# A change to a kernel

A Trainium2 kernel in raw Bass. Each change is traced through the code before it is run; then its result is given, and at the end why.

## The inputs

From the reference program:

~~~python
D_MODEL = 2048
BATCH = 1
SEQ = 256
DEPTH = 2
GRID_W = 64
CTX_LEN = 256
EPS = 1e-6
NA_HEADS = 16
NA_HEAD_DIM = 128
NA_WIDTH = NA_HEADS * NA_HEAD_DIM
NA_KH = 8
NA_KW = 16
SSD_HEAD_DIM = 64
SSD_WIDTH = D_MODEL
SSD_HEADS = SSD_WIDTH // SSD_HEAD_DIM
SSD_GROUPS = 8
SSD_HPG = SSD_HEADS // SSD_GROUPS
SSD_STATE = 128
SSD_CONV = 5
SSD_CHUNK = 128
SSD_XBC = SSD_WIDTH + 2 * SSD_GROUPS * SSD_STATE
SC_WIDTH = D_MODEL
SC_CONV = 3
MIX_WIDTH = NA_WIDTH + SSD_WIDTH
COL_Q = 0
COL_GATE_A = COL_Q + NA_WIDTH
COL_Z = COL_GATE_A + NA_WIDTH
COL_K = COL_Z + SSD_WIDTH
COL_V = COL_K + NA_WIDTH
COL_XBC = COL_V + NA_WIDTH
COL_DT = COL_XBC + SSD_XBC
EVEN_IN = COL_DT + 2 * SSD_HEADS
ODD_IN = 4 * SC_WIDTH
N_EVEN = (DEPTH + 1) // 2
N_ODD = DEPTH // 2
DEPTH_2 = 1
CHUNK = 64
Q_BLOCK = 128
HEAD_DIM = 128
D_MIX = D_MODEL
D_SB = D_MIX // 2
D_CH = D_MIX - D_SB
N_HEADS_SB = D_SB // HEAD_DIM
N_HEADS_CH = D_CH // HEAD_DIM
LEFT_CHUNKS = 8
BAND = LEFT_CHUNKS + 1
REL_CLIP = 256
def setup_inputs(seed=0):
    out = dict(first_inputs(seed))
    for name, value in second_inputs(seed + 1).items():
        if name != "x":
            out[name + "_2"] = value
    return out
def setup_inputs(seed=0):
    import zlib
    import numpy as np
    out = dict(_drawn_inputs(seed))
    spreads = {}
    factors = {'ctx': 2.874,
     'ssd_conv_b': 7.522,
     'ssd_d': 7.229,
     'ssd_norm_g': 4.451,
     'q_norm_g': 8.0,
     'k_norm_g': 8.0,
     'na_rpb': 8.0,
     'norm_g_2': 6.776,
     'q_norm_g_2': 8.0,
     'k_norm_g_2': 8.0,
     'rel_bias_2': 8.0}
    for name, (base, spread) in spreads.items():
        noise = np.random.default_rng([zlib.crc32(name.encode()), seed]).standard_normal(out[name].shape)
        drawn = base * np.exp(spread * noise) if base else spread * noise
        out[name] = jnp.asarray(drawn.astype(out[name].dtype))
    for name, factor in factors.items():
        out[name] = (out[name] * factor).astype(out[name].dtype)
    return out
~~~

## The kernel

This version passes the check below. Parts that the changes do not touch are left out, as marked.

~~~python
from contextlib import ExitStack
import concourse.bass as bass
import numpy as np
from concourse import mybir
F32 = mybir.dt.float32
ALU = mybir.AluOpType
ACT = mybir.ActivationFunctionType
AX = mybir.AxisListType
ds = bass.ds
P = 128
D = 2048
DC = D // P
T = 256
# ... lines 14 to 46 left out
N_CONSTS = _at
# ... lines 48 to 83 left out
def program(nc, ctx, ins, out, scratch, x_scratch, y_scratch, f_scratch, z_scratch):
    def sb(name, *shape):
        return ctx.enter_context(nc.sbuf_tensor(name, [P, *shape], F32))
    def sem(name):
        return ctx.enter_context(nc.semaphore(name))
    w = [sb(f"w{s}", DC, TILE) for s in range(SLOTS)]
    cst = sb("cst", N_CONSTS)
# ... lines 91 to 115 left out
    bank = [ctx.enter_context(nc.psum_tensor(f"bank{i}", [P, 512], F32)) for i in range(6)]
    wide = ctx.enter_context(nc.psum_tensor("wide", [P, 1024], F32))
    def const(name):
        a, n = CONSTS[name]
        return cst[:, a:a + n]
# ... lines 121 to 123 left out
    IDENT, ANTI, ONES, BIG_GE = const("ident"), const("anti"), const("ones"), const("big_ge")
# ... lines 125 to 201 left out
    q2raw, k2raw, q2, k2, znegs = (L(2, T) for _ in range(5))
# ... lines 203 to 207 left out
    zabs, zlog, stay, prob2 = (L(3 * P) for _ in range(4))
# ... lines 209 to 237 left out
    b, g, before = 0, 0, None
    for ph in PHASES:
        BANKS[ph[0]], GROUPS[ph[0]], EARLIER[ph[0]] = b, g, before
        b, g, before = b + ph[1] * ph[2], g + ph[1], ph
    PHASE = {ph[0]: ph for ph in PHASES}
# ... lines 243 to 286 left out
    def banks_of(phase, s):
        if early_phase(phase):
            return ((bank[0], bank[1]), (bank[3], bank[4]))[s % 2]
        return ((bank[0], bank[1]), (bank[2], wide[:, 512:1024]))[(s + (phase == "out2")) % 2]
    def emptied(phase, i, s):
        return BANKS[phase] + i * PHASE[phase][2] + 2 * s + (2 if phase != "out2" else -2)
    def squares_bank(i):
        return wide[:, 0:512] if is_first(i) else bank[4][:, :]
# ... lines 295 to 307 left out
    ada_used, ada_row = sem("ada_used"), sem("ada_row")
# ... lines 309 to 313 left out
    cols_pe, cols_dve, c_exp, c_silu, mod_ready = (
        sem(n) for n in ("cols_pe", "cols_dve", "c_exp", "c_silu", "mod_ready"))
# ... lines 316 to 319 left out
    def names(prefix, *which):
        return [sem(f"{prefix}_{n}") for n in which]
# ... lines 322 to 325 left out
    (s_conv, s_exp, s_silu, s_pads, s_xt, s_xtk, s_xe, s_cb, s_st, s_h, s_dd, s_ed, s_wm, s_yi, s_ys, s_t1, s_yz,
     s_rz, s_yn, s_ft, s_y) = names("ssd", "conv", "exp", "silu", "pads", "xt", "xtk", "xe", "cb", "st", "h", "dd",
# ... lines 328 to 345 left out
    def _(gp):
# ... lines 347 to 370 left out
    def _(sp):
# ... lines 372 to 396 left out
                    sp.dma_start(xrow[:, 2 + tb, :], ins["ctx"][0][tb * P:(tb + 1) * P, :]).then_inc(ctx_in, 16)
        sp.wait_ge(ada_used, 5)
        b, q = EARLY_PE[7]
        sp.dma_start(early(1)[:, 0:2, :], early_columns(b, q, (0, 1))).then_inc(early_half[1], 16)
        sp.dma_start(early(1)[:, 2:4, :], early_columns(b, q, (2, 3))).then_inc(w_loaded[1], 16)
        def slot_free(phase, i, s):
            if isinstance(i, int) and i == 0:
                prev = EARLIER[phase]
                if phase == "ssd":
                    return sp.wait_ge(acc_full, na_filled((39, 37, 38)[s]))
                name, n, per, used = prev
                if phase == "sco":
                    return wide_free(14 + s // 2)
                return sp.wait_ge(acc_full, BANKS[name] + (n - 1) * per + used[s])
            _, _, per, used = PHASE[phase]
            sp.wait_ge(acc_full, BANKS[phase] + (i - 1) * per + used[s])
        def wide_free(d):
            sp.wait_ge(acc_full, BANKS["sc"] + 4 * d + 2)
            sp.wait_ge(t_made, TILES["sc"] + d + 1)
        def na_biases(a):
            at = a * (2 * 465) if isinstance(a, int) else sp.snap(a * (2 * 465))
            wait(sp, na_max, 4 * a)
            for h in range(2):
                for half in range(2):
                    src = bass.AP(ins["na_rpb"].tensor, at + h * 465 + (5 - (1 - half)) * 31 - 48,
                                  [[1, NA_COLS], [31, 6], [1, NA_COLS]])
                    sp.dma_start(hankel[half * 64:half * 64 + 64, h, :, :], src).then_inc(na_hk_in, 16)
        for n in (0, 2, 1, *range(3, 40)):
            if n < 3:
                sp.wait_ge(ada_used, (4, 8, 6)[n])
            else:
                sp.wait_ge(acc_full, na_filled(n - 3))
            at = (COL_Q, COL_GATE, COL_K, COL_V, COL_Z)[n % 5] + (n // 5) * TILE
            if n == 0:
                sp.dma_start(w[0][:, 0:EIGHT, :], w_in[:, 0:EIGHT, at:at + TILE]).then_inc(early_half[0], 16)
                sp.dma_start(w[0][:, EIGHT:DC, :], w_in[:, EIGHT:DC, at:at + TILE]).then_inc(w_loaded[0], 16)
            else:
                load(na_slot(n), w_in[:, :, at:at + TILE])
            if n == 2:
                sp.wait_ge(xt_act, EIGHT)
                sp.dma_start(x_scratch, xT[:, :, :].rearrange("p a b -> p (a b)")).then_inc(x_moved, 16)
            if n % 5 == 1 and n > 5:
                na_biases(n // 5 - 1)
        na_biases(7)
        def ssd(i):
            at = columns(i, COL_X)
            half = [COL_B + i * P, COL_C + i * P] if isinstance(i, int) else [
                sp.snap(i * P + COL_B), sp.snap(i * P + COL_C)]
            if is_first(i):
                sp.wait_ge(acc_full, na_filled(38))
                load(2, w_in[:, :, ds(at, TILE)])
            else:
                slot_free("ssd", i, 0)
                load(0, w_in[:, :, ds(at, TILE)])
            if isinstance(i, int) and i == 1:
                load(2, w_out[0][:, :, TILE:2 * TILE])
            slot_free("ssd", i, 1)
            for n in range(2):
                sp.dma_start(w[1][:, :, n * P:(n + 1) * P], w_in[:, :, ds(half[n], P)]).then_inc(w_loaded[1], 16)
        iterations(sp, 8, ssd)
        def out_proj(i):
            at = [sp.snap(i * (2 * TILE) + n * TILE) if not isinstance(i, int) else (2 * i + n) * TILE for n in range(2)]
            for s in range(SLOTS):
                if is_first(i) and s == 3:
                    sp.wait_ge(s_y, 16)
                else:
                    slot_free("out", i, s)
                if is_first(i) and s == 0:
                    sp.wait_ge(y_saved, 16 * 8)
                    sp.dma_start(yT[:, 0:DC, :].rearrange("p a b -> p (a b)"), y_scratch).then_inc(y_back, 16)
                if not (is_first(i) and s == 2):
                    load(s, w_out[s % 2][:, :, ds(at[s // 2], TILE)])
                if is_first(i) and s == 0:
                    sp.wait_ge(f_saved, 16 * 6)
                    sp.dma_start(yT[:, DC:DC + 12, :].rearrange("p a b -> p (a b)"), f_scratch[:, 0:12 * T]).then_inc(f_back, 16)
                if is_first(i) and s == 1:
                    sp.dma_start(xT[:, :, :].rearrange("p a b -> p (a b)"), x_scratch).then_inc(x_moved, 16)
                if is_first(i) and s == 2:
                    sp.wait_ge(f_saved, 16 * 7)
                    sp.dma_start(yT[:, DC + 12:DC + 14, :].rearrange("p a b -> p (a b)"),
                                 f_scratch[:, 12 * T:14 * T]).then_inc(f_back, 16)
        iterations(sp, 4, out_proj)
        def four(phase, src, starts, step, n, peeled=2):
            def body(i):
                at = [c + i * step if isinstance(i, int) else sp.snap(i * step + c) for c in starts]
                for s in range(SLOTS):
                    slot_free(phase, i, s)
                    load(s, src[:, :, ds(at[s], TILE)])
                    if phase == "out2" and s == 1 and is_first(i):
                        ch_biases(3)
            iterations(sp, n, body, peeled)
        def ch_biases(a):
            at = a * (2 * RELN) if isinstance(a, int) else sp.snap(a * (2 * RELN))
            sp.wait_ge(ch_mask, 1)
            wait(sp, ch_max, 4 * a)
            for h in range(2):
                for half, n in ((0, T), (1, T - 64)):
                    src = bass.AP(ins["rel_rev"].tensor, at + h * RELN + 1 + half * 64, [[1, 64], [1, n]])
                    sp.dma_start(hank2[half * 64:half * 64 + 64, h, 0:n], src).then_inc(ch_hk_in, 16)
        for d in range(16):
            at = (3, 1, 2, 0)[d % 4] * D + (d // 4) * 2 * TILE
            for n in range(2):
                s = 2 * (d % 2) + n
                if d < 2:
                    slot_free("sc", 0, s)
                elif n == 0:
                    wide_free(d - 2)
                load(s, w_sc[:, :, at + n * TILE:at + (n + 1) * TILE])
        four("sco", w_sco, [n * TILE for n in range(4)], 4 * TILE, 2)
        four("sb", w_in2, [n * 1024 for n in (0, 1, 3, 2)], TILE, 4)
        def ch(i):
            at = [4096 + n * 1024 + i * TILE if isinstance(i, int) else sp.snap(i * TILE + (4096 + n * 1024))
                  for n in (0, 1, 3, 2)]
            for s in range(SLOTS):
                slot_free("ch", i, s)
                load(s, w_in2[:, :, ds(at[s], TILE)])
                if s == 1 and not is_first(i):
                    ch_biases(i - 1)
        iterations(sp, 4, ch)
        four("out2", w_out2, [n * TILE for n in range(4)], 4 * TILE, 2)
    @block.tensor
    def _(pe):
        def mm(dst, lhsT, rhs, start=True, stop=True, free=False):
            return nc.tensor.matmul(dst, lhsT, rhs, start=start, stop=stop, skip_group_check=free)
        def tr(dst, src, n=P):
            return nc.tensor.transpose(dst, src, IDENT[0:n, 0:n])
        def loaded(s, phase, i):
            pe.wait_ge(w_loaded[s], loads(s, phase, i))
        def accumulate(phase, n, i):
            k = BANKS[phase] + i * PHASE[phase][2] + n
            wait(pe, acc_free, k - 1)
            return bank[n % 2]
        def featured(dst, s, ch, width, ready=None, chunks=range(DC)):
            for kc in chunks:
                if ready:
                    pe.wait_ge(norm_out, ready(kc))
                last = mm(dst, w[s][:, kc, ch * P:(ch + 1) * P], hT[:, kc, 0:width], kc == 0, kc == DC - 1)
            return last
        def tokened(dst, s, tb, width=TILE, weights=None):
            src = w[s] if weights is None else weights
            for kc in range(DC):
                last = mm(dst, hT[:, kc, tb * P:(tb + 1) * P], src[:, kc, 0:width], kc == 0, kc == DC - 1)
            return last
        pe.wait_ge(c_in, 48)
        tr(bank[2][:, 0:32], crow[0:32, :], 32).then_inc(cols_pe, 1)
        def rows_turned(k):
            pe.wait_ge((x_in, ctx_in)[k], 32)
            for m in range(EIGHT):
                n = EIGHT * k + m
                wait(pe, xt_act, n - 1)
                for c in range(2):
                    for tb in range(2):
# ... lines 549 to 554 stand in the diff
        def norm_halves(n, last):
            pe.wait_ge(norm_sum, n + 1)
            mm(bank[2][:, 0:T], ONES, ssq[:, 0:T], True, False)
            mm(bank[2][:, 0:T], ONES, ssq[:, T:2 * T], False, False)
            pe.wait_ge(norm_sq, 2 + 9 * n)
            mm(bank[2][:, 0:T], ONES, last, False, True).then_inc(norm_mm, 1)
        pe.wait_ge(c_silu, 1)
        pair = sil.rearrange("p (a b) -> p b a", a=2)
        def early_place(b, ch):
            at = (b % 2) * 16 + ch * 2
            return bank[0 if b < 2 else 3][:, at:at + 2]
        def early_tile(t):
            b, q = EARLY_PE[t]
            s = EARLY_SLOT[t]
            if t == 6:
                pe.wait_ge(w_loaded[s], 16)
            else:
                pe.wait_ge(early_half[s], 16 * (1 + EARLY_SLOT[:t].count(s)))
            tile = w[s][:, :, :].rearrange("p a b -> p (a b)").rearrange("p (a b) -> p a b", a=4)
            for kc in range(4):
                if kc == 2 and t != 6:
                    pe.wait_ge(w_loaded[s], 16 * (1 + EARLY_SLOT[:t].count(s)))
                for half in range(2):
                    last = mm(wide[0:2, half * 512:(half + 1) * 512], pair[:, 4 * q + kc, :],
                              tile[:, kc, half * 512:(half + 1) * 512], t in (0, 4) and kc == 0, t in (3, 7) and kc == 3)
            last.then_inc(ada_used, 1)
        def early_turn(n, b):
            pe.wait_ge(ada_row, 2 * n + 2)
            for ch in range(8):
                row = arow[n % 2][:, ch // 2, (ch % 2) * P:(ch % 2 + 1) * P]
                last = tr(early_place(b, ch), row, 2)
            return last
        def early_sums(b, k):
            for ch in range(8):
                last = tr(EARLY_BANKS[k][ch // 4][:, (ch % 4) * P:(ch % 4 + 1) * P], eaccs[b][:, k, ch * P:(ch + 1) * P])
            return last
        rows_turned(0)
        early_tile(0)
        early_tile(1)
        early_tile(2)
        rows_turned(1)
        pe.wait_ge(params_in, 16 * 19)
        for n in range(4):
            last = tr(bank[2][:, n * P:(n + 1) * P], prm[:, n, :])
        last.then_inc(cols_pe, 1)
        early_tile(3)
        early_turn(0, 0)
        early_tile(4)
        pe.wait_ge(early_taken, 4)
        pe.wait_ge(xt_act, DC)
# ... lines 605 to 619 stand in the diff
            for qb in range(2):
                mm(bank[3 + qb][:, :], qhat[:, h, qb * P:(qb + 1) * P], khat[:, h, :]).then_inc(na_sc, 1)
        def na_transposes(a, h):
            pe.wait_ge(na_pn, 4 * a + 2 * h + 2)
            wait(pe, na_pts, 2 * a + h)
            for kb in range(4):
                for qb in range(2):
                    last = tr(wide[:, kb * T + qb * P:kb * T + (qb + 1) * P], prob[:, qb, kb * P:(kb + 1) * P])
            last.then_inc(na_pt, 1)
        def na_values(a, h):
            pe.wait_ge(na_pts, 2 * a + h + 1)
            pe.wait_ge(n_made, 7 * a + 6)
            wait(pe, na_y, 2 * a + h)
            for kb in range(4):
                last = mm(bank[5][:, 0:T], vtok[:, kb, h * P:(h + 1) * P], probT[:, kb, :], kb == 0, kb == 3)
            last.then_inc(na_po, 1)
        def late_folded(a):
            pe.wait_ge(late_added, a + 1)
            mm(bank[3][:, 0:32], FOLD, late_rows).then_inc(late_sum, 1)
        def product(dst, weights, tokens, ready=None, turned=False, chunks=range(EIGHT)):
            for kc in chunks:
                if ready:
                    pe.wait_ge(ready[0], ready[1] + kc + 1)
                a, b = weights[:, kc, :], tokens[:, kc, :]
                last = mm(dst, b if turned else a, a if turned else b, kc == 0, kc == EIGHT - 1)
            return last
        def na_unit(i, u, midway=None):
            j = (0, 1, 2, 2, 3, 3, 4)[u]
            n, k = 5 * i + j, 14 * i + 2 * u
            s, turned = na_slot(n), j > 2
            x, sums = (HC, C_SUM) if u in (3, 5) else (H, X_SUM)
            if n > 0:
                pe.wait_ge(w_loaded[s], 16 * (EARLY[s] + n // 3 + 1))
            a = lambda m: bank[0][:, m * P:(m + 1) * P]
            b = lambda m: bank[1][:, m * P:(m + 1) * P]
            wait(pe, acc_free, k - 1)
            if n == 0:
                pe.wait_ge(early_half[0], 48)
                featured(bank[0][:, 0:T], s, 0, T, lambda kc: kc + 1, range(EIGHT))
                pe.wait_ge(w_loaded[0], 16 * (EARLY[0] + 1))
                featured(bank[0][:, 0:T], s, 0, T, lambda kc: kc + 1, range(EIGHT, DC)).then_inc(acc_full, 1)
                featured(bank[1][:, 0:T], s, 1, T).then_inc(acc_full, 1)
                return
            if i == 0 and u == 3:
                pe.wait_ge(norm_out, 2 * DC)
            product(a(0), quarter(s, 0, 0), x(0, 0), None, turned)
            product(a(1), quarter(s, 1, 0), x(0, 1), None, turned)
            t1, t2, t4 = na_places(n)
            if i == 0:
                pe.wait_ge(s_made, 4 if u < 3 else 8)
            pe.wait_ge(na_t, 3 * n - 2)
            product(a(2), t1, sums[1], None, turned)
            pe.wait_ge(na_t, 3 * n - 1)
            product(a(3), t2, sums[2], None, turned).then_inc(acc_full, 1)
            if midway:
                midway()
            pe.wait_ge(acc_free, k)
            product(b(0), quarter(s, 0, 1), sums[3], None, turned)
            product(b(1), quarter(s, 1, 1), sums[4], None, turned)
            pe.wait_ge(na_t, 3 * n)
            product(b(2), t4, x(1, 1), None, turned).then_inc(acc_full, 1)
        def na_sums(i, n, sq):
            pe.wait_ge(na_sqd, 3 * i + n + 1)
            wait(pe, na_lnfree, 3 * i + n)
            mm(bank[2][:, :], ONES, sq).then_inc(na_ss, 1)
        def na(i):
            first = is_first(i)
            a = i - 1
            na_unit(i, 0)
            if not first:
                na_scores(a, 0)
            na_unit(i, 1)
            if not first:
                na_transposes(a, 0)
                na_scores(a, 1)
            na_sums(i, 0, qsq)
            na_unit(i, 2)
            if not first:
                na_values(a, 0)
                na_transposes(a, 1)
            na_unit(i, 3)
            if not first:
                na_values(a, 1)
                late_folded(a)
            na_unit(i, 4)
            if not first:
                pe.wait_ge(mod_ready, i + 1)
            na_sums(i, 1, ksq[:, 0, :])
            na_unit(i, 5, lambda: na_sums(i, 2, ksq[:, 1, :]))
            na_unit(i, 6)
        for i in range(8):
# ... lines 711 to 722 stand in the diff
            mm(o[:, 0:32], LE, fwd(0))
            mm(o[:, 64:96], LE, fwd(1), True, False)
            mm(o[:, 64:96], ONES, fwd(0), False, True)
            mm(o[:, 96:128], GE, bwd(1))
            mm(o[:, 32:64], GE, bwd(0), True, False)
            mm(o[:, 32:64], ONES, bwd(1), False, True)
            mm(o[:, 192:224], GT, fwd(3))
            mm(o[:, 128:160], GT, fwd(2), True, False)
            mm(o[:, 128:160], ONES, fwd(3), False, True)
            mm(o[:, 160:192], LT, bwd(2))
            mm(o[:, 224:256], LT, bwd(3), True, False)
            mm(o[:, 224:256], ONES, bwd(2), False, True).then_inc(d_cs, 1)
        def rows_of_dt():
            pe.wait_ge(d_csout, 3)
            for tb in range(2):
                last = tr(bank[4][0:NDT, tb * P:(tb + 1) * P], cs[:, tb, :])
            last.then_inc(d_rows, 1)
        def ssd_turned(s):
            pe.wait_ge(s_silu, 4 * s + 3)
            wait(pe, s_t1, 2 * s)
            for tb in range(4):
                for c in range(2):
                    tr(wide[:, tb * TILE + c * P:tb * TILE + (c + 1) * P], xc[:, c, tb * P:(tb + 1) * P])
            for jb in range(2):
                last = tr(bank[5][:, jb * P:(jb + 1) * P], bT[:, T + jb * P:T + (jb + 1) * P])
            last.then_inc(s_xt, 1)
        def ssd_pairs(s):
            pe.wait_ge(s_silu, 4 * s + 4)
            for jb in range(2):
                last = mm(bank[2][:, jb * T:(jb + 1) * T], bT[:, jb * P:(jb + 1) * P], cmT[:, :])
            last.then_inc(s_cb, 1)
        def ssd_x(g, part):
            dst = accumulate("ssd", part, g)
            t1, t2, t4 = (x_places[:, m, :, :] for m in range(3))
            a, b = dst[:, 0:T], dst[:, T:2 * T]
            if part == 0:
                pe.wait_ge(s_made, 12)
                product(a, quarter(0, 0, 1), XC(0, 0))
                ssd_turned(g - 1)
                last = product(b, quarter(0, 1, 1), XC(0, 1))
            elif part == 1:
                pe.wait_ge(x_t, 3 * g - 1)
                product(a, t2, XC_SUM[2])
                ssd_pairs(g - 1)
                last = product(b, quarter(0, 0, 0), XC_SUM[3])
            elif part == 2:
                product(a, t1, XC_SUM[1])
                ssd_within(g - 1, 1)
                last = product(b, quarter(0, 1, 0), XC_SUM[4])
            else:
                pe.wait_ge(x_t, 3 * g)
                last = product(a, t4, XC(1, 1))
            last.then_inc(acc_full, 1)
        def ssd(g):
            first = is_first(g)
            s = g - 1
            loaded(2 if first else 0, "ssd", g)
            if first:
                dst = accumulate("ssd", 0, g)
                featured(dst[:, :], 2, 0, T + TC, None, range(EIGHT))
                na_scores(7, 0)
# ... lines 784 to 794 left out
            else:
# ... lines 796 to 799 left out
                wait(pe, s_y, 2 * s)
# ... lines 801 to 816 left out
            featured(dst[:, 0:T], 1, 1, T).then_inc(acc_full, 1)
            if first:
                rows_of_dt()
            if not first:
                ssd_features(s)
        def out_half(cb, ch, half, chunks=range(DC)):
            dst = bank[cb][:, ch * T:(ch + 1) * T]
            for kc in chunks:
                last = mm(dst, w[2 * cb + half][:, kc, ch * P:(ch + 1) * P], yT[:, half * DC + kc, :],
                          half + ch + kc == 0, half + ch == 2 and kc == DC - 1, True)
            return last
        def out_first(cb, ch, chunks=range(DC)):
            if ch == 0:
                loaded(2 * cb, "out", 0)
                pe.wait_ge(acc_free, BANKS["out"] + cb - 1)
            out_half(cb, ch, 0, chunks)
        def ssd_across(s):
            pe.wait_ge(s_h, s + 1)
            pe.wait_ge(s_xtk, s + 1)
            for ib, dst in enumerate((bank[5][:, :], wide[:, 0:512])):
                last = mm(dst, cmT[:, ib * P:(ib + 1) * P], hst)
            last.then_inc(s_ys, 1)
        def ssd_within(s, r):
            if r == 0:
                pe.wait_ge(s_xtk, s + 1)
                wait(pe, s_yz, 1 * s)
            pe.wait_ge(s_wm, 4 * s + r + 1)
            for ib in range(2):
                o = ib * TILE + r * 64
                for jb in range(2):
                    last = mm(bank[4][:, o:o + 64], wm[:, r % 2, jb * T + ib * P:jb * T + (ib + 1) * P],
                              xtk[:, jb, r * 64:(r + 1) * 64], jb == 0, jb == 1)
            last.then_inc(s_yi, 1)
        def ssd_features(s):
            pe.wait_ge(s_yn, 2 * s + 2)
            for c in range(2):
                for ib in range(2):
                    last = tr(bank[3][:, c * T + ib * P:c * T + (ib + 1) * P], yz[:, ib, c * P:(c + 1) * P])
            last.then_inc(s_ft, 1)
        iterations(pe, 8, ssd)
        pe.wait_ge(y_back, 16)
        out_first(1, 0)
        ssd_turned(7)
        ssd_pairs(7)
        out_first(1, 1, range(EIGHT))
        pe.wait_ge(s_xtk, 8)
        pe.wait_ge(s_xe, 8)
        pe.wait_ge(s_y, 14)
        for d in range(2):
            for jb in range(2):
                last = mm(bank[3][:, d * TILE:(d + 1) * TILE], btk[:, jb, :], xe[:, d, jb, :], jb == 0, jb == 1)
        last.then_inc(s_st, 1)
        out_first(1, 1, range(EIGHT, DC))
        ssd_within(7, 0)
        out_first(0, 0)
        ssd_within(7, 1)
        out_first(0, 1)
        ssd_within(7, 2)
        ssd_across(7)
        ssd_within(7, 3)
        loaded(1, "out", 0)
# ... lines 878 to 889 stand in the diff
                for kc in range(EIGHT):
                    last = mm(dst, weights[:, kc, :], tokens[:, kc, :], clears and half + kc == 0, half == 1 and kc == EIGHT - 1, True)
                return last
            s = 2 * (tile % 2) + half
            pair = (bank[3], bank[4]) if tile % 2 == 0 else (bank[0], bank[1])
            loaded(s, "out", tile // 2)
            x, sums, (t1, t2, t4) = OUT_IN[half], OUT_SUM[half], [(sums_x, sums_y)[half][:, m, :, :] for m in range(3)]
            a = lambda m: pair[0][:, m * P:(m + 1) * P]
            b = lambda m: pair[1][:, m * P:(m + 1) * P]
            if half == 0 and tile > 2:
                pe.wait_ge(acc_free, BANKS["out"] + 2 * tile - 2)
            add(a(0), quarter(s, 0, 0), x(0, 0), True)
            add(a(1), quarter(s, 1, 0), x(0, 1), False)
            pe.wait_ge(s_made, 16 + 4 * half)
            pe.wait_ge(o_t, 2 * tile + half - 3)
            add(a(3), quarter(s, 0, 1), sums[3], False)
            last = add(a(2), t2, sums[2], False)
            if half == 1:
                last.then_inc(acc_full, 1)
            add(b(0), t1, sums[1], True)
            add(b(1), quarter(s, 1, 1), sums[4], False)
            last = add(b(2), t4, x(1, 1), False)
            last.then_inc(acc_full if half == 1 else o_half, 1)
        for tile in range(2, 7):
            for half in range(2):
                out_products(tile, half)
        for half in range(2):
            loaded(2 + half, "out", 3)
        pe.wait_ge(acc_free, BANKS["out"] + 12)
        for ch in range(2):
            for k in range(2 * DC):
# ... lines 921 to 927 stand in the diff
                if 4 * i + s == 3:
                    pe.wait_ge(o_made, 2)
                return
            for g in (2 * s, 2 * s + 1):
                pe.wait_ge(acc_free, BANKS[phase] + i * PHASE[phase][2] + g - (1 if phase == "sc" and is_first(i) and g < 2 else 3))
        def seven(phase, s, i, x, sums, rows=None, made=None, turned=False, midway=None, rest=None):
            loaded(s, phase, i)
            banks_free(phase, s, i)
            pair = banks_of(phase, s)
            a = lambda n: pair[0][:, n * P:(n + 1) * P]
            b = lambda n: pair[1][:, n * P:(n + 1) * P]
            t = sums_of(phase, s)
            if rest is None:
                product(a(0), quarter(s, 0, 0), x(0, 0), rows, turned)
            product(a(1), quarter(s, 1, 0), x(0, 1), rows and (rows[0], rows[1] + EIGHT), turned, rest or range(EIGHT))
            pe.wait_ge(t_made, TILES[phase] + 4 * i + s + 1)
            if made is None:
                product(a(3), quarter(s, 0, 1), sums[3], None, turned)
                product(a(2), t[:, 1, :, :], sums[2], None, turned).then_inc(acc_full, 1)
                if midway:
                    midway()
                product(b(0), t[:, 0, :, :], sums[1], None, turned)
                product(b(1), quarter(s, 1, 1), sums[4], None, turned)
                product(b(2), t[:, 2, :, :], x(1, 1), None, turned).then_inc(acc_full, 1)
            else:
                product(b(2), t[:, 2, :, :], x(1, 1))
                summed(phase, s, sums, made)
        def summed(phase, s, sums, made):
            pair, t = banks_of(phase, s), sums_of(phase, s)
            a = lambda n: pair[0][:, n * P:(n + 1) * P]
            b = lambda n: pair[1][:, n * P:(n + 1) * P]
            pe.wait_ge(s_made, made + 1)
            product(a(3), quarter(s, 0, 1), sums[3])
            pe.wait_ge(s_made, made + 2)
            product(b(0), t[:, 0, :, :], sums[1])
            pe.wait_ge(s_made, made + 3)
            product(a(2), t[:, 1, :, :], sums[2]).then_inc(acc_full, 1)
            pe.wait_ge(s_made, made + 4)
            product(b(1), quarter(s, 1, 1), sums[4]).then_inc(acc_full, 1)
        def sc_double(d, midway=None):
            k, s = BANKS["sc"] + 4 * d, 2 * (d % 2)
            lo, hi = slice(0, TILE), slice(TILE, 2 * TILE)
            a, b, c, e = WIDE_BANKS
            q = lambda n, m: wide_quarter(d, n, m)
            t1, t2, t4 = (sums_wide[:, m, :, :] for m in range(3))
            freed = lambda n: pe.wait_ge(acc_free, k + n - 3 if d > 0 else k)
            rows = (norm_out, 2 * DC) if d == 0 else None
            loaded(s, "sc", d // 2)
            freed(0)
            product(a[:, lo], q(0, 0), H(0, 0), rows, True)
            product(a[:, hi], q(1, 0), H(0, 1), rows and (rows[0], rows[1] + EIGHT), True).then_inc(acc_full, 1)
            loaded(s + 1, "sc", d // 2)
            if d == 0:
                pe.wait_ge(t_made, 1)
                product(e[:, lo], t4, H(1, 1), None, True)
                pe.wait_ge(s_made, 21)
                product(b[:, hi], q(0, 1), H_SUM[3], None, True)
                pe.wait_ge(s_made, 22)
                product(c[:, lo], t1, H_SUM[1], None, True)
                pe.wait_ge(s_made, 23)
                product(c[:, hi], t2, H_SUM[2], None, True)
                pe.wait_ge(s_made, 24)
                product(b[:, lo], q(1, 1), H_SUM[4], None, True).then_inc(acc_full, 3)
                return
            freed(1)
            product(b[:, lo], q(1, 1), H_SUM[4], None, True)
            pe.wait_ge(t_half, d + 1)
            product(b[:, hi], q(0, 1), H_SUM[3], None, True).then_inc(acc_full, 1)
            if midway:
                midway()
            freed(2)
            product(c[:, lo], t1, H_SUM[1], None, True)
            pe.wait_ge(t_made, TILES["sc"] + d + 1)
            product(c[:, hi], t2, H_SUM[2], None, True).then_inc(acc_full, 1)
            freed(3)
            product(e[:, lo], t4, H(1, 1), None, True).then_inc(acc_full, 1)
        def rows_to_columns(made, j, free, rows):
            pe.wait_ge(made, j + 1)
            wait(pe, free[0], free[1])
            for f in range(4):
                for tb in range(2):
                    last = tr(wide[:, f * T + tb * P:f * T + (tb + 1) * P], rows[:, tb, f * P:(f + 1) * P])
            return last
        def u_columns(j):
            rows_to_columns(u_made, j, (sc_y, 4 * j), c_rows).then_inc(u_turned, 1)
        def gb_columns(j):
            rows_to_columns(gb_made, j, (u_in, j + 1), h_rows).then_inc(gb_turned, 1)
        for d in range(16):
            j, m = d // 4, d % 4
            if m == 3:
                sc_double(d, lambda: u_columns(j))
            elif m == 0 and j > 0:
                sc_double(d, lambda: gb_columns(j - 1))
            else:
                sc_double(d)
        begun, ended = range(4), range(4, EIGHT)
        pe.wait_ge(sc_y, 12)
        def first_quarters(s):
            loaded(s, "sco", 0)
            banks_free("sco", s, 0)
            product(banks_of("sco", s)[0][:, 0:P], quarter(s, 0, 0), Y(0, 0))
            product(banks_of("sco", s)[0][:, P:2 * P], quarter(s, 1, 0), Y(0, 1), None, False, begun)
        def last_quarter(chunks):
            product(banks_of("sco", 0)[1][:, 2 * P:3 * P], sums_of("sco", 0)[:, 2, :, :], Y(1, 1), None, False, chunks)
        first_quarters(0)
        first_quarters(1)
        gb_columns(3)
        pe.wait_ge(t_made, TILES["sco"] + 1)
        last_quarter(begun)
        pe.wait_ge(sc_y, 16)
        product(banks_of("sco", 0)[0][:, P:2 * P], quarter(0, 1, 0), Y(0, 1), None, False, ended)
        last_quarter(ended)
        summed("sco", 0, Y_SUM, 28)
        seven("sco", 1, 0, Y, Y_SUM, rest=ended)
        for t in range(2, 7):
            seven("sco", t % 4, t // 4, Y, Y_SUM)
        loaded(3, "sco", 1)
        banks_free("sco", 3, 1)
        for ch, dst in enumerate(banks_of("sco", 3)):
            for kc in range(DC):
# ... lines 1048 to 1053 stand in the diff
            mm(bank[3][:, 0:T], k2[:, h, 0:P], q2[:, h, :])
            mm(bank[3][:, T:T + P], k2[:, h, P:T], q2[:, h, P:T]).then_inc(sb_z, 1)
        def sb_weights(a, h):
            pe.wait_ge(sb_stay, 2 * a + h + 1)
            wait(pe, sb_p, 2 * a + h)
            o = bank[4]
            mm(o[:, 0:3 * P], GE, stay, True, False, True)
            mm(o[:, P:T], ONES, stay[:, T:T + P], False, True, True).then_inc(sb_w, 1)
        def values2(phase, a, h, p_ready, src, po, y):
            pe.wait_ge(p_ready, 2 * a + h + 1)
            pe.wait_ge(c_made, TILES[phase] + 4 * a + 4)
            wait(pe, y, 2 * a + h)
            o = bank[5][:, 0:T]
            mm(o, v2[:, 0, h * P:(h + 1) * P], src[:, 0:T], True, False)
            mm(o[:, P:T], v2[:, 1, h * P:(h + 1) * P], src[:, T:T + P], False, True).then_inc(po, 1)
        def sb_one(a):
            sb_weights(a, 0)
            sb_scores(a, 1)
        def sb_two(a):
            values2("sb", a, 0, sb_p, prob2, sb_po, sb_y)
            sb_weights(a, 1)
        def sb_three(a):
            values2("sb", a, 1, sb_p, prob2, sb_po, sb_y)
        def sbreak(i):
            first = is_first(i)
            a = i - 1
            if first:
                seven("sb", 0, i, H, H_SUM, (norm_out, 3 * DC), 32)
            else:
                seven("sb", 0, i, H, H_SUM)
                sb_scores(a, 0)
            seven("sb", 1, i, H, H_SUM, midway=None if first else lambda: sb_one(a))
            seven("sb", 2, i, H, H_SUM, midway=None if first else lambda: sb_two(a))
            if not first:
                sb_three(a)
            seven("sb", 3, i, H, H_SUM, turned=True)
        iterations(pe, 4, sbreak)
        def ch_scores(a, h):
            pe.wait_ge(ch_kq, 2 * a + 2)
            wait(pe, ch_p, 4 * a + 2 * h)
            mm(bank[3][:, 0:P], q2[:, h, 0:P], k2[:, h, 0:P]).then_inc(ch_sc, 1)
            mm(bank[3][:, P:3 * P], q2[:, h, P:T], k2[:, h, :]).then_inc(ch_sc, 1)
        def ch_transposes(a, h):
            pe.wait_ge(ch_pn, 4 * a + 2 * h + 2)
            wait(pe, ch_pts, 2 * a + h)
            for n in range(3):
                last = tr(wide[:, n * P:(n + 1) * P], prob2[:, n * P:(n + 1) * P])
            last.then_inc(ch_pt, 1)
        def ch_sums(i, n, sq):
            pe.wait_ge(ch_sq, 2 * i + n + 1)
            wait(pe, ch_lnfree, 2 * i + n)
            mm(squares_bank(i), ONES, sq.rearrange("p a b -> p (a b)")).then_inc(ch_ss, 1)
        def ch_values(a, h):
            values2("ch", a, h, ch_pts, prob2T, ch_po, ch_y)
        def chband(i):
            first = is_first(i)
            a = i - 1
            seven("ch", 0, i, H, H_SUM)
            if first:
                sb_scores(3, 0)
            else:
# ... lines 1115 to 1155 left out
        def rows(n):
            pe.wait_ge(o_made, n + 1)
            wait(pe, o_rows, n)
            for tb in range(2):
                for c in range(2):
                    last = tr(wide[:, tb * TILE + c * P:tb * TILE + (c + 1) * P], o_col[:, n % 2, c, tb * P:(tb + 1) * P])
# ... lines 1162 to 1169 left out
        for ch, dst in enumerate(banks_of("out2", 3)):
# ... lines 1171 to 1177 left out
    def _(act):
# ... lines 1179 to 1196 left out
        act.dma_start(cst[:, P:N_CONSTS], ins["consts"][:, P:N_CONSTS]).then_inc(consts_in, 16)
# ... lines 1198 to 1211 left out
        def early_rows(n):
            act.wait_ge(ada_used, (4, 8)[n])
            for half in range(2):
                A(arow[n % 2][:, 2 * half:2 * half + 2, :],
                  wide[0:2, half * 512:(half + 1) * 512].rearrange("p (a b) -> p a b", a=2), ACT.Copy).then_inc(ada_row, 1)
# ... lines 1217 to 1234 left out
        act.wait_ge(mod_ready, 1)
# ... lines 1236 to 1387 left out
        def feature_store(s):
            act.wait_ge(s_y, 2 * s + 2)
# ... lines 1390 to 1492 left out
        act.wait_ge(mod_ready, 9)
# ... lines 1494 to 1497 left out
        def sc_double(d):
# ... lines 1499 to 1501 left out
            for n, src in enumerate(WIDE_BANKS):
# ... lines 1503 to 1505 left out
                if m == 3 and n == 1:
                    act.wait_ge(u_turned, j + 1)
                    A(u_pad[:, :, 1:T + 1], wide[:, :].rearrange("p (a b) -> p a b", a=4), ACT.Copy).then_inc(u_in, 1)
# ... lines 1509 to 1600 left out
        def rows_out(n):
# ... lines 1602 to 1604 left out
            A(o_row.rearrange("p a b -> p (a b)"), wide[:, 0:2 * TILE], ACT.Copy).then_inc(o_rows, 1)
# ... lines 1606 to 1617 left out
    def _(dve):
# ... lines 1619 to 1624 left out
        def looped(n, steps, body, last=0):
# ... lines 1626 to 1703 left out
        v.tensor_tensor(mod[:, 0, 0:16, :], bank[0][:, 0:32].rearrange("p (a b) -> p a b", b=2), bias[:, 0:16, :],
                        ALU.add).then_inc(mod_ready, 1)
# ... lines 1706 to 1725 left out
        def na_turned(a, h):
            dve.wait_ge(na_pt, 2 * a + h + 1)
            wait(dve, na_po, 2 * a + h)
            v.tensor_copy(flat(probT), wide[:, :]).then_inc(na_pts, 1)
# ... lines 1730 to 1766 left out
        def late_mod(a):
# ... lines 1768 to 1773 left out
            last.then_inc(mod_ready, 1)
# ... lines 1775 to 1955 left out
        def weights(s, r, link):
            dve.wait_ge(s_ed, 4 * s + r + 1)
            wait(dve, s_yi, 4 * s + max(r - 1, 0))
            wait(dve, s_wm, 4 * s + r)
            at = lambda jb, d: dt[:, jb, ds(d * 32 + 4 * s + r, 1)]
            f, b, o, cb = decay[:, r % 2, 0, :], decay[:, r % 2, 1, :], wm[:, r % 2, :], bank[2]
            blk = lambda n: slice(n * P, (n + 1) * P)
            for dst, src, scalar, c in (
                    (o[:, blk(0)], f[:, blk(0)], at(0, 0), cbf[:, 0, :]), (o[:, blk(1)], f[:, blk(1)], at(0, 0), cb[:, blk(1)]),
                    (o[:, blk(3)], f[:, blk(2)], at(1, 0), cbf[:, 1, :]), (wtmp[:, 0, :], b[:, blk(0)], at(0, 1), cbb[:, 0, :]),
                    (o[:, blk(2)], b[:, blk(1)], at(1, 1), cb[:, blk(2)]), (wtmp[:, 1, :], b[:, blk(2)], at(1, 1), cbb[:, 1, :])):
# ... lines 1967 to 2002 left out
        def combine(s, link):
            dve.wait_ge(s_ys, s + 1)
            for ib, src in enumerate((bank[5][:, :], wide[:, 0:512])):
# ... lines 2006 to 2010 left out
            dve.wait_ge(s_yi, 4 * s + 4)
# ... lines 2012 to 2022 left out
        def features(s):
# ... lines 2024 to 2027 left out
            for c in range(2):
                v.tensor_scalar(chunk(yT, DC + 2 * s + c) if last else yfeat[:, c, :], bank[3][:, c * T:(c + 1) * T],
                                col("ssd_norm_g", 2 * s + c), None, ALU.mult).then_inc(s_y, 1)
# ... lines 2031 to 2065 left out
        def turned(s):
            dve.wait_ge(s_xt, s + 1)
            v.tensor_copy(flat(xtk), wide[:, :])
# ... lines 2069 to 2086 left out
        def combine(phase, i, s, dst, link, turned=False):
# ... lines 2088 to 2207 left out
        dve.wait_ge(mod_ready, 9)
# ... lines 2209 to 2211 left out
        dve.wait_ge(s_y, 16)
# ... lines 2213 to 2235 left out
        def gated(j):
            dve.wait_ge(gb_turned, j + 1)
            y = yT[:, 4 * j:4 * j + 4, :]
            v.tensor_tensor(y, y, wide[:, :].rearrange("p (a b) -> p a b", a=4), ALU.mult).then_inc(sc_y, 4)
# ... lines 2240 to 2345 left out
        def ch_turned(a, h):
            dve.wait_ge(ch_pt, 2 * a + h + 1)
            wait(dve, ch_po, 2 * a + h)
            v.tensor_copy(prob2T, wide[:, 0:3 * P]).then_inc(ch_pts, 1)
# ... lines 2350 to 2444 left out
~~~

## The check

Each version is built for the chip and then run in the instruction-level simulator with its race detector on. The run must end, and the outputs must be finite and agree with the reference within bounds. A version can fail by a data race, a semaphore race, a deadlock, NaN or inf, wrong values, a read of memory that it has not written, or a refusal by the build. The simulator fills memory that was never written with NaN and refuses most reads of bytes that still belong to an earlier tile. The race detector takes semaphore waits and drains, with what follows from them, as order. Queue order serves between TensorE's matmuls and transposes, except in the row-tile case below; on another engine it does not order a compute instruction's write after an earlier compute instruction's read, whatever the distance. It also counts as data races, when nothing orders them, two engines on one PSUM bank and 32-partition quadrant, reads included; two matmuls from different row tiles of one tiling mode into one bank and quadrant; and two Pool instructions in which different Q7 cores both read or both write the same 16 partitions, the cores being counted from each operand's start partition. A wait on an engine's compute instruction covers its earlier compute instructions. Most reads of SBUF or PSUM bytes last written under another tensor's name are refused, padding included.

## Change 1, to the kernel above

~~~diff
--- before.py
+++ after.py
@@ -549,6 +549,9 @@
                         last = tr(bank[(1, 5)[n % 2]][:, (2 * c + tb) * P:(2 * c + tb + 1) * P],
                                   xrow[:, 2 * k + tb, (2 * m + c) * P:(2 * m + c + 1) * P])
                 last.then_inc(xt_pe, 1)
+        def held(dst, n):
+            for _ in range(n):
+                mm(dst, ONES, cst[:, 0:T])
         def norm_sums(n, width):
             pe.wait_ge(norm_sum, n + 1)
             mm(bank[2][:, 0:width], ONES, ssq[:, 0:width]).then_inc(norm_mm, 1)
@@ -605,15 +608,17 @@
         for k in range(2):
             early_sums(3, k)
         early_tile(5)
-        early_tile(6)
         pe.wait_ge(consts_in, 16)
         pe.wait_ge(cols_dve, 2)
         norm_sums(0, T + TC)
+        held(bank[0][:, T:2 * T], 6)
+        early_tile(6)
         early_tile(7)
         pe.wait_ge(early_taken, 8)
         early_sums(2, 0).then_inc(ada_used, 1)
         early_sums(2, 1)
         early_turn(1, 1).then_inc(ada_used, 1)
+        held(bank[0][:, T:2 * T], 5)
         def na_scores(a, h):
             pe.wait_ge(na_kq, 3 * a + 3)
             wait(pe, na_p, 4 * a + 2 * h)
@@ -711,12 +716,12 @@
             na(i)
         def steps_of_dt():
             pe.wait_ge(wdt_in, 16)
-            pe.wait_ge(mod_ready, 9)
             for tb in range(4):
                 last = tokened(bank[2][:, tb * NDT:(tb + 1) * NDT], 0, tb, NDT, wdt)
             last.then_inc(d_full, 1)
         def sums_of_dt():
             pe.wait_ge(d_a, 1)
+            pe.wait_ge(mod_ready, 9)
             F, B = slice(0, 32), slice(32, 64)
             fwd, bwd = lambda tb: dA[:, tb, F], lambda tb: dA[:, tb, B]
             o = bank[3]
@@ -878,12 +883,13 @@
         pe.wait_ge(f_back, 32)
         out_half(0, 0, 1, range(14))
         ssd_features(7)
+        out_half(0, 1, 1, range(14))
         pe.wait_ge(s_y, 16)
         pe.wait_ge(f_back, 32)
         for cb in range(2):
             loaded(2 * cb + 1, "out", 0)
             for ch in range(2):
-                last = out_half(cb, ch, 1, range(14, DC) if cb + ch == 0 else range(DC))
+                last = out_half(cb, ch, 1, range(14, DC) if cb == 0 else range(DC))
             last.then_inc(acc_full, 2)
         def out_products(tile, half):
             def add(dst, weights, tokens, clears):
@@ -921,7 +927,9 @@
                 last = mm(bank[ch][:, 0:T], w[2 + k // DC][:, k % DC, ch * P:(ch + 1) * P], yT[:, k, :],
                           k == 0, k == 2 * DC - 1)
             last.then_inc(acc_full, 1)
+        held(wide[:, 0:T], 2)
         norm_halves(1, squared[:, 1, 1, :])
+        held(wide[:, 0:T], 4)
         def banks_free(phase, s, i):
             if phase == "out2":
                 pe.wait_ge(acc_free, max(BANKS["out2"], emptied("out2", i, s) - 4))
@@ -1048,6 +1056,7 @@
                 last = mm(dst[:, 0:T], w[3][:, kc, ch * P:(ch + 1) * P], yT[:, kc, :], kc == 0, kc == DC - 1)
             last.then_inc(acc_full, 1)
         norm_halves(2, hT[:, DC - 1, 0:T])
+        held(wide[:, 0:T], 3)
         def sb_scores(a, h):
             pe.wait_ge(sb_kq, 2 * a + 2)
             wait(pe, sb_stay, 2 * a + h)
~~~

### Trace

1. Hunks:
- H1 defines `held`: matmuls of `ONES` by `cst[:, 0:T]`, default `start=True, stop=True`, no waits, no increments.
- H2 moves `early_tile(6)` behind `norm_sums(0, ...)` and adds `held(bank[0][:, T:2*T], 6)` and `(…, 5)`. It touches bank[0], wide, `ada_used`, `mod_ready`.
- H3 moves `wait_ge(mod_ready, 9)` from `steps_of_dt` (bank[2]) to `sums_of_dt` (bank[3]).
- H4 hoists `out_half(0, 1, 1, range(14))` above `s_y >= 16` (bank[0], w[1], yT).
- H5 adds `held(wide[:, 0:T])`, 2 before and 4 after `norm_halves(1)`.
- H6 adds `held(wide[:, 0:T], 3)` after `norm_halves(2)`.

2. Operands: lhsT [128,128] and rhs [128,256] are fp32 in SBUF. The output is 256 columns in one bank on 128 partitions. `cst[:, P:]` arrives under `consts_in`, and `pe.wait_ge(consts_in, 16)` precedes the first `held`. Columns 0:P have a load that is left out. `IDENT` stands first in the constant list and PE has used it since its first `tr`.

3. Who reads bank[0] at the first `held`? `early_turn(0, 0)` writes `early_place(0, ch)`, columns 0:16. `early_turn(1, 1)` writes 16:32. The VectorE reader is `tensor_tensor(mod..., bank[0][:, 0:32]...).then_inc(mod_ready, 1)`, which needs both turns. At the first `held` only turn 0 is issued, so that reader cannot have started. The Trainium skill, PSUM page, states that `first_mm` clears bits and not data, so columns 0:16 keep their values. `EARLY_BANKS` is left out. Only k = 0, 1 with `ch // 4` in {0, 1} appear, four banks, and columns 256:512 of bank[0] under a transpose sum cannot be confirmed from the printed lines.

4. `ada_used` count: tiles 0–3 give 1–4, tiles 4–7 give 5–8, `early_sums(2, 0)` gives 9, `early_turn(1, 1)` gives 10. This agrees with `early_rows` waiting (4, 8) and SP waiting (4, 8, 6) and 5. Tiles 5, 6, 7 stay in order, so every value keeps its meaning. Does the delay of tile 6 close a cycle? `norm_sums(0)` waits for `norm_sum >= 1` and `cols_dve >= 2`, which previously had to come before increment 8. They now have to come before increment 7, and no printed wait names 7. The open group in `wide[0:2]` is untouched, since `held` writes bank[0].

5. Second `held` on bank[0]: it follows `early_turn(1, 1).then_inc(ada_used, 1)` directly. That increment (10) is the last signal after the writes of columns 16:32, so it is the only printed signal that can release the VectorE read of `bank[0][:, 0:32]`. The wait line itself is left out. The five `held` matmuls are issued after the incrementing instruction, so a wait on 10 does not cover them. They carry no wait for `mod_ready >= 1` either.

6. Could VectorE be held until after them by something else? The next PE increment is in `na_unit(0, 0)`: `featured(bank[0][:, 0:T], ..., lambda kc: kc + 1)` waits for `norm_out >= 1` and then raises `acc_full`. That write into bank[0] must come after the VectorE read in the passing version, through `norm_out`, with ScalarE waiting `mod_ready >= 1`. The read therefore cannot wait on it. No PE increment lies between 10 and that point, so the read is ordered neither before nor after `held`. The columns are disjoint (0:32 against 256:512), but the bank is the same and all four quadrants are used. The PSUM page states that two engines on one bank and quadrant collide even on disjoint columns, and the check counts this as a data race.

7. H3: the last increment (9) comes from `late_mod(7)`, which follows `late_folded` writing `bank[3][:, 0:32]`. The wait now stands before the first write of `o = bank[3]`. `steps_of_dt` writes bank[2], whose earlier reader is tied to `na_lnfree`. The call sites in lines 784–794 are left out, so the bank[2] order is not settled here.

8. H4: group (cb 0, ch 1, half 1) now runs kc 0..13 early and 14..15 in the loop, 16 chunks once each. `start` is false because half + ch + kc ≥ 2. `stop` falls at kc = 15. It reads yT[16:30] under `f_back >= 32` and w[1] under `loaded(1, "out", 0)`, both already waited for. `ssd_features(7)` writes bank[3], so bank[0]'s bits survive.

9. H5 and H6: `wide[:, 0:256]` was last read by `combine(7)` through `wide[:, 0:512]`, which lies before `s_yn` and so before `s_y >= 16`. In H6 the last reader is `gated(3)`, covered by `pe.wait_ge(sc_y, 16)`. `banks_of("sco", 3)` uses bank[3] and bank[4], so the evacuation there is in a different bank from `held`. `WIDE_BANKS` is left out.

10. Weighing: H4 and H6 close on printed waits, and H3, H5 and step 3 leave small open parts. The fault of steps 5–6 is structural: five TensorE writes to bank[0] with no semaphore between them and the VectorE read released by `ada_used` = 10. It does not depend on the schedule and arrives early, before any of the later hunks runs. The forecast is a PSUM bank conflict reported as a data race.

Verdict before the run: it fails with a data race (chance of passing: 7 in 100).

### Result

The version failed with a data race.

~~~text
PsumBankConflict: PSUM bank conflict (core 0): DVE READ(bank0) and the earlier PE WRITE(bank0) both use PSUM bank 0, partitions 0-31, and nothing orders them: the earlier instruction is PE instruction #193 and engine DVE is only synchronized with PE instructions through #188.
Prior Instruction I-931 :  PE Matmult out=[dt.float32@bank0_set+256:[[512, 128], [1, 256]]] in=[dt.float32@cst_set:[[1216, 128], [1, 256]], dt.float32@cst_set+256:[[1216, 128], [1, 128]]] start_tensor_calc=True stop_tensor_calc=True tile_size=(128, 128) tile_position=(0, 0) 
Current Instruction I-11981 : DVE TensorTensor wait:S[ada_used]>=10 out=[dt.float32@mod_set:[[192, 128], [1, 32]]] in=[dt.float32@bank0_set:[[512, 128], [1, 32]], dt.float32@colp_set:[[512, 128], [1, 16], [0, 2]]] op=AluOpType.add  update:S[mod_ready]++1
~~~

## Trying a fix

Steps 5 and 6 found it: PE #193 is the last of five `held` matmuls behind #188, whose `ada_used` 10 releases the DVE read. A repair needs another bank; `wide` is free once `early_turn(1, 1)` waits `ada_row` 4, and the position stays.

~~~diff
--- before.py
+++ after.py
@@ -619,5 +619,5 @@
         early_sums(2, 1)
         early_turn(1, 1).then_inc(ada_used, 1)
-        held(bank[0][:, T:2 * T], 5)
+        held(wide[:, 0:T], 5)
         def na_scores(a, h):
             pe.wait_ge(na_kq, 3 * a + 3)
~~~

The late matmuls leave bank 0, so the read at `ada_used` 10 meets only earlier writes. In `wide`, tile 7 has closed its group and `ada_row` 4 covers both ScalarE copies; the next printed reader, `na_turned`, waits for later transposes. No count changes. The remaining risk is a left-out use of `wide`, or a fault in the later hunks H3 to H6, whose printed waits appear to close. Chance of passing: 86 in 100.

The patched version passed the check.

The run confirms that bank 0 no longer has the conflict; the patched version was not run on a chip. The patch cures the fault and keeps the count and place of the fillers, with no added wait. "A repair needs another bank" is too strong: the same matmuls placed before `early_turn(1, 1)` would be covered by its increment. That order was not run, and it rests on `EARLY_BANKS`, which is left out. The other hunks passed together; no run tested one alone.

## Why change 1 failed

The rule that decides the case is the check's: two engines on one PSUM bank and 32-partition quadrant need an order, whichever columns they use. A wait on a TensorE compute instruction covers the compute instructions before it and none behind it.

The kernel before the change had no filler there. Its next printed write to bank[0], in `na_unit(0, 0)`, waits for `norm_out`.

A chip is exposed too (not run): the Trainium skill, "PSUM — Partial Sum Buffer", reports a collision error and mostly wrong read data when a TensorE write overlaps a VectorE read in one bank and quadrant, disjoint columns included.

The trace in hindsight. Steps 5 and 6 decided it and hold, with the count from step 4. Step 5 inferred the left-out VectorE wait, and the message prints it. Step 6 rested on a left-out link from `mod_ready` to `norm_out`, and step 2 on the unprinted load of `cst[:, 0:P]`. Step 9 names the banks of `banks_of("sco", 3)`, which also rest on the left-out `early_phase`; the other printed choice, bank[2] and `wide[:, 512:1024]`, would be apart from `held` as well. The patched version keeps the first `held` on bank[0], the moved `mod_ready` wait and the `held` calls on `wide`, so its pass answers the doubts of steps 3, 7 and 9 for the simulator.

To carry over. When filler matmuls are added after a `then_inc`, find which other engine that increment releases and check whether it touches the same PSUM bank and quadrant. Unused columns of that bank are not a safe target unless a wait orders the fillers and the other engine's access.
